# Gated convolution and pooling encoder with routed expert feed-forward layers

A Trainium2 kernel in Tile, and a series of changes to it. Each change is traced through the code, then its result is given.

A loop of 24 trips projects normalised rows through `w_in` with TensorE, as high/low float32r products, and forms the gated tiles `U` and the ungated tiles `Z`. The convolution runs partly on TensorE from shifted copies that pass through `u_d` in DRAM; its output and the pooling output go to `yT_d`, where `ln_steps` normalises the convolution half in place. A second loop of segments applies the output projection, the residual, the router softmax and the top-k lists. The rows picked for 16 experts are then gathered, turned and multiplied by streamed expert weights, and a last loop adds the gated per-layer input and the final norm. Tiles come from pools with a fixed slot count per tag, and the framework derives the semaphore waits from tile accesses and slot reuse.

## The inputs

The reference program's inputs, by name, type and shape:

~~~text
x_prompt: float32 [1, 512, 1024]
x_sample: float32 [1, 1024, 1024]
p_prompt: float32 [1, 1, 512, 256]
p_sample: float32 [1, 1, 1024, 256]
norm1_g: float32 [1, 1024]
w_in: float32 [1, 1024, 1536]
conv_k: float32 [1, 31, 1, 512]
conv_b: float32 [1, 512]
conv_ln_g: float32 [1, 512]
conv_ln_b: float32 [1, 512]
pool_w: float32 [1, 4, 128, 128]
pool_scale: float32 [1, 4, 128]
w_out: float32 [1, 1024, 1024]
norm2_g: float32 [1, 1024]
w_router: float32 [1, 1024, 16]
w_gate: float32 [1, 16, 1024, 2048]
w_up: float32 [1, 16, 1024, 2048]
w_down: float32 [1, 16, 2048, 1024]
w_ple: float32 [1, 256, 1024]
w_pg: float32 [1, 1024, 1024]
b_pg: float32 [1, 1024]
final_g: float32 [1024]
~~~

## The kernel

This version passes the check below. Parts that the changes do not touch are left out, as marked.

~~~python
from contextlib import ExitStack
import concourse.bass as bass
from concourse import mybir
from concourse._compat import with_exitstack
F32 = mybir.dt.float32
F32R = mybir.dt.float32r
BF16 = mybir.dt.bfloat16
I32 = mybir.dt.int32
U32 = mybir.dt.uint32
AF = mybir.ActivationFunctionType
OP = mybir.AluOpType
AX = mybir.AxisListType
PSUM = bass.MemoryType.PSUM
SBUF = bass.MemoryType.SB
P = 128
D = 1024
KD = D // P
LP, LS = 512, 1024
T = LP + LS
CW = 512
KS = 31
NE = 16
FE = 2048
KF = FE // P
CP, CS = 64, 128
PLE = 256
EPS = 1e-6
NQ4 = 4
KP = 4 * NQ4
@with_exitstack
def encoder(ctx: ExitStack, tc, xp, xs_, pp, ps_, norm1_g, w_in, conv_k, conv_b, ln_g, ln_b, pool_w,
# ... lines 32 to 40 left out
    def rows_of(d, r0, n):
        return d["p"][r0:r0 + n, :] if r0 < LP else d["s"][r0 - LP:r0 - LP + n, :]
    def xrow(r0, n):
        return xp[0, r0:r0 + n, :] if r0 < LP else xs_[0, r0 - LP:r0 - LP + n, :]
    def prow(r0, n):
        return pp[0, 0, r0:r0 + n, :] if r0 < LP else ps_[0, 0, r0 - LP:r0 - LP + n, :]
    def yrow(r0, n):
        return yp[0, r0:r0 + n, :] if r0 < LP else ys[0, r0 - LP:r0 - LP + n, :]
# ... lines 49 to 51 left out
    def lpool(name, bufs, st=None):
        return (st or lft).enter_context(tc.tile_pool(name=name, bufs=bufs, side="left"))
    def rpool(name, bufs, st=None):
        return (st or rgt).enter_context(tc.tile_pool(name=name, bufs=bufs, side="right"))
    const = rpool("const", 1)
    small = rpool("small", 4)
    ident = const.tile([P, P], F32, name="ident")
    anti_s = const.tile([P, P], F32, name="anti_s")
    anti_p = const.tile([P, P], F32, name="anti_p")
    icnt = const.tile([P, 2, 4, 8], F32, name="icnt")
# ... lines 62 to 68 left out
    vT = const.tile([P, 32], F32, name="vT")
    kT = const.tile([P, 4, 32], F32, name="kT")
    g1T, g2T, cbT = vT[:, 0:8], vT[:, 8:16], vT[:, 16:20]
    lgT, lbT, psT = vT[:, 20:24], vT[:, 24:28], vT[:, 28:32]
    wr = const.tile([P, KD, NE], F32, name="wr")
    sel = const.tile([P, NE], F32, name="sel")
    idx_s = const.tile([P, NE], I32, name="idx_s")
    idx_p = const.tile([P, NE], I32, name="idx_p")
    idx_pp = const.tile([P, NE // 2], I32, name="idx_pp")
    gt_s = const.tile([P, NE], F32, name="gt_s")
    gt_p = const.tile([P, NE], F32, name="gt_p")
    def mm3(out, wh, wl, xh, xl, first, last):
        nc.tensor.matmul(out, wh, xh, start=first, stop=False)
        nc.tensor.matmul(out, wh, xl, start=False, stop=False)
        nc.tensor.matmul(out, wl, xh, start=False, stop=last)
    BLK = [LP, LP + 512, 0]
    OUT0 = [LP, LP + 496, 0]
    OUTN = [496, 528, 512]
    ROW = [LP + i * P for i in range(8)] + [i * P for i in range(4)]
    LN = [(0, 2), (2, 1), (3, 2), (5, 2), (7, 1), (8, 2), (10, 2)]
    ps_stack = ExitStack()
    ctx.enter_context(ps_stack)
    ps_z = ps_stack.enter_context(tc.tile_pool(name="psZ", bufs=5, space=PSUM))
    ps_ab = ExitStack()
    ctx.enter_context(ps_ab)
    ps_a = ps_ab.enter_context(tc.tile_pool(name="psA", bufs=1, space=PSUM))
    ps_m = ps_ab.enter_context(tc.tile_pool(name="psM", bufs=1, space=PSUM))
# ... lines 96 to 108 left out
    jp = a1.tile([P, P], I32, name="jp")
    nc.gpsimd.iota(jp, pattern=[[1, P]], base=0, channel_multiplier=-1)
    nc.vector.tensor_scalar(ident, jp, 0.0, None, op0=OP.is_equal)
    def newton(v, y, n, eng):
        t = small.tile([P, 4], F32, name="nw_t")[:, :n]
        for _ in range(3):
            if n == 1 and eng is nc.vector:
                eng.scalar_tensor_tensor(t, y, v, y, op0=OP.mult, op1=OP.mult)
            else:
                eng.tensor_mul(t, y, y)
                eng.tensor_mul(t, t, v)
            eng.tensor_scalar(t, t, -0.5, 1.5, op0=OP.mult, op1=OP.add)
            eng.tensor_mul(y, y, t)
    def seed(v, n):
        si = small.tile([P, 4], F32, name="nw_i")[:, :n]
        y = small.tile([P, 4], F32, name="nw_y")[:, :n]
        nc.vector.tensor_scalar(si.bitcast(I32), v.bitcast(I32), 1, None, op0=OP.logical_shift_right)
        nc.vector.tensor_scalar(y.bitcast(I32), si.bitcast(I32), -1.0, float(0x5F3759DF), op0=OP.mult, op1=OP.add)
        return y
    XR, SSQ, RS = {}, {}, {}
    def x_load(t):
        if t in (2, 3):
            if t == 2:
                XR["23"] = gp.tile([P, 2, D], F32, name="u4", bufs=1)
            XR[t] = XR["23"][:, t - 2, :]
        else:
            XR[t] = stg.tile([P, D], F32, name="st")
        nc.sync.dma_start(XR[t], xrow(ROW[t], P))
    def x_sq(t, w):
        if t % w == 0:
            SSQ["x"] = small.tile([P, 4], F32, name="xsq")
        junk = a1.tile([P, D], BF16, name="junk")
        nc.scalar.activation(junk, XR[t], AF.Square, accum_out=SSQ["x"][:, t % w:t % w + 1])
    def x_rs(t, w, eng=nc.vector):
        v = SSQ.pop("x")[:, :w]
        nc.vector.tensor_scalar(v, v, 1.0 / D, EPS, op0=OP.mult, op1=OP.add)
        y = seed(v, w)
        newton(v, y, w, eng)
        for i in range(w):
            RS[t + i] = y[:, i:i + 1]
    def x_scale(t):
        if t < 4:
            nc.vector.tensor_scalar(XR[t], XR[t], RS.pop(t), None, op0=OP.mult)
        else:
            nc.scalar.activation(XR[t], XR[t], AF.Copy, scale=RS.pop(t))
    xTh, xTl = {}, {}
    def x_T(t, between=None):
        x = XR.pop(t)
        h, i = divmod(t, 2)
        if i == 0:
            xTh[h] = xTp.tile([P, KD, 256], F32R, name="xTh")
            xTl[h] = xTp.tile([P, KD, 256], F32R, name="xTl")
        for q in range(2):
            pt = ps_z.tile([P, 4, P], F32, name="pz")
            for k in range(4):
                d = 4 * q + k
                nc.tensor.transpose(pt[:, k, :], x[:, d * P:(d + 1) * P], ident)
            oh = xTh[h][:, 4 * q:4 * q + 4, i * P:(i + 1) * P]
            nc.scalar.activation(oh, pt, AF.Copy)
            nc.vector.tensor_sub(xTl[h][:, 4 * q:4 * q + 4, i * P:(i + 1) * P], pt, oh.bitcast(F32))
            if q == 0 and between:
                between()
    WI, WRAW = {}, {}
    def wi_load(n):
        c, j = divmod(n, 3)
        if n % 4 < 2:
            WRAW[n] = lnp.tile([P, KD, P], F32, name=("lb", "sq")[n % 4])
        else:
            WRAW[n] = stg.tile([P, KD, P], F32, name="st")
        f = (4 + c, c, 8 + c)[j]
        nc.sync.dma_start(WRAW[n], w_in[0, :, f * P:(f + 1) * P].rearrange("(k p) n -> p k n", p=P))
    def wi_mul(n):
        nc.vector.tensor_mul(WRAW[n], WRAW[n], g1T[:, :, None].to_broadcast([P, KD, P]))
    def wi_hi(n):
        c, j = divmod(n, 3)
        if c not in WI:
            WI[c] = (wbig.tile([P, KD, 3 * P], F32R, name="wb"), wbig.tile([P, KD, 3 * P], F32R, name="wb"))
        nc.scalar.activation(WI[c][0][:, :, j * P:(j + 1) * P], WRAW[n], AF.Copy)
    def wi_lo(n):
        c, j = divmod(n, 3)
        w = slice(j * P, (j + 1) * P)
        nc.vector.tensor_sub(WI[c][1][:, :, w], WRAW.pop(n), WI[c][0][:, :, w].bitcast(F32))
    x_load(0)
    vraw = a1.tile([32, P], F32, name="vraw")
# ... lines 193 to 197 left out
    x_load(3)
    wi_load(2)
    wi_load(3)
    vraw2 = a1.tile([24, P], F32, name="vraw2")
    kraw = a1.tile([KS, CW], F32, name="pl")
    for src, r, n in ((norm2_g[0], 0, 8), (conv_b[0], 8, 4), (ln_g[0], 12, 4), (ln_b[0], 16, 4),
                      (pool_scale[0].rearrange("g c -> (g c)"), 20, 4)):
        nc.sync.dma_start(vraw2[r:r + n, :], src.rearrange("(r c) -> r c", c=P))
    nc.sync.dma_start(kraw, conv_k[0, :, 0, :])
    pw = gp.tile([P, 544], F32, name="ws")[:, :512].rearrange("p (g d) -> p g d", g=4)
    nc.sync.dma_start(pw, pool_w[0].rearrange("g c d -> c g d"))
    nc.sync.dma_start(wr, w_router[0].rearrange("(k p) e -> p k e", p=P))
    pv = ps_m.tile([P, 512], F32, name="pm")
    nc.tensor.transpose(pv[:, 0:8], vraw[:8, :], ident[:8, :8])
    nc.vector.tensor_copy(g1T, pv[:, 0:8])
    def params():
        pv = ps_m.tile([P, 512], F32, name="pm")
        nc.tensor.transpose(pv[:, 0:24], vraw2, ident[:24, :24])
        for c in range(4):
            nc.tensor.transpose(pv[:, 32 + 32 * c:32 + 32 * c + KS], kraw[:, c * P:(c + 1) * P], ident[:KS, :KS])
        nc.vector.tensor_copy(vT[:, 8:32], pv[:, 0:24])
        nc.vector.tensor_copy(kT[:, :, 0:KS], pv[:, 32:160].rearrange("p (c k) -> p c k", c=4)[:, :, 0:KS])
# ... lines 220 to 223 left out
    x_scale(1)
    wi_mul(0)
    x_T(0, lambda: wi_mul(1))
    wi_hi(0)
    wi_lo(0)
    x_T(1)
    wi_hi(1)
    x_sq(2, 2)
    x_sq(3, 2)
    wi_load(4)
    wi_mul(2)
    wi_lo(1)
    wi_load(5)
    wi_hi(2)
    x_rs(2, 2)
    wi_lo(2)
    wi_load(6)
    x_scale(2)
    x_scale(3)
    diag = a1.tile([P, 4, 4, NQ4, 32], F32, name="diag")
    pwh = a1.tile([P, 4, P], F32R, name="pwh")
    pwl = a1.tile([P, 4, P], F32R, name="pwl")
    KS4 = {}
    def kshift():
        pk = ps_m.tile([P, 512], F32, name="pm")
        for j in range(4):
            for sh in range(4):
                nc.tensor.matmul(pk[32 * sh:32 * sh + 32, 16 * j:16 * j + 16].rearrange("p (c q) -> p c q", c=4),
                                 ident[:, 32 * j:32 * j + 32], kT[:, :, sh:sh + 4 * NQ4 - 3:4], start=True, stop=True,
                                 skip_group_check=True)
        t = KS4["t"] = yo.tile([P, 528], F32, name="yc")
        nc.vector.tensor_copy(t[:, 0:64], pk[:, 0:64])
        nc.vector.tensor_reduce(t[:, 64:96], ident.rearrange("p (j c) -> p c j", j=4), axis=AX.X, op=OP.add)
    def diags():
        t = KS4.pop("t")
        nc.vector.tensor_mul(diag.rearrange("p j c q d -> p (j c q) d"), t[:, None, 64:96].to_broadcast([P, 64, 32]),
                             t[:, 0:64, None].to_broadcast([P, 64, 32]))
    def consts2():
        nc.scalar.activation(pwh, pw, AF.Copy)
        nc.vector.tensor_sub(pwl, pw, pwh.bitcast(F32))
    def consts3():
        jq = a1.tile([P, P], I32, name="jp")
        nc.gpsimd.iota(jq, pattern=[[1, P]], base=0, channel_multiplier=1)
        jr = a1.tile([P, P], F32, name="vraw")
# ... lines 268 to 274 left out
    uhalo = a1.tile([P, 4, 31], F32, name="uhalo")
    zhalo = a1.tile([P, 4, 24], F32, name="zhalo")
    UOFF = [15, 31, 15]
    ZOFF = [8, 24, 8]
    U, Z, PZ = {}, {}, {}
    def z_mm(b, c, h, mid, job, it):
        hh = 2 * b + h
        pz = ps_z.tile([P, 2, 256], F32, name="pz")
        wh, wl = WI[c]
        for j in (0, 1, 2):
# ... lines 285 to 288 left out
            if j == 2:
                pq = ps_z.tile([P, 2, 256], F32, name="pz")
# ... lines 291 to 299 left out
    def z_out(b, c, h):
        if h == 0:
            U[b, c] = up.tile([P, 560], F32, name="u")
            Z[b, c] = zpp.tile([P, 544], F32, name="z")
            if b in (0, 2):
                nc.vector.memset(U[b, c][:, 0:15], 0.0)
                nc.vector.memset(Z[b, c][:, 0:8], 0.0)
            else:
                nc.vector.tensor_copy(U[b, c][:, 0:31], uhalo[:, c, :])
                nc.vector.tensor_copy(Z[b, c][:, 0:24], zhalo[:, c, :])
            if b:
                nc.vector.memset(U[b, c][:, UOFF[b] + 512:UOFF[b] + 527], 0.0)
                nc.vector.memset(Z[b, c][:, ZOFF[b] + 512:ZOFF[b] + 520], 0.0)
        pz, pq = PZ.pop((b, c, h))
        sg = gp.tile([P, 256], F32, name="sg")
        nc.scalar.activation(sg, pz[:, 0, :], AF.Sigmoid)
        nc.vector.tensor_mul(U[b, c][:, UOFF[b] + h * 256:UOFF[b] + (h + 1) * 256], pz[:, 1, :], sg)
        nc.scalar.activation(Z[b, c][:, ZOFF[b] + h * 256:ZOFF[b] + (h + 1) * 256], pq[:, 0, :], AF.Copy)
        if h == 1:
            w = UOFF[b] + (527 if b else 512)
            nc.scalar.dma_start(u_d[4 * b + c, :, :w], U[b, c][:, :w])
        if b == 0 and h == 1:
            nc.scalar.activation(uhalo[:, c, :], U[b, c][:, 15 + 481:15 + 512], AF.Copy)
            nc.scalar.activation(zhalo[:, c, :], Z[b, c][:, 8 + 488:8 + 512], AF.Copy)
    PT, ACC, PL, U4 = {}, {}, {}, {}
    CUT_V = (KP, KP + 7, KP + 11, KS)
    def cut(n, bank, room):
        m = min(n, 512)
        return [(0, bank[:, :m])] + ([(m, room[:, :n - m])] if m < n else [])
    def u_shift(b, c):
        w = min(OUTN[b], 512) + KP - 4
        U4[b, c] = gp.tile([P, 4, 524], F32, name="u4", bufs=1)
        for sh in range(4):
            nc.sync.dma_start(U4[b, c][32 * sh:32 * sh + 32, :, :w],
                              u_d[4 * b + c, :, sh:sh + w].rearrange("(j p) t -> p j t", j=4))
    def taps_pe(b, c):
        u = U4.pop((b, c))
        m = min(OUTN[b], 512)
        pt = PT[b, c] = ps_z.tile([P, 512], F32, name="pz")
        for q in range(NQ4):
            for j in range(4):
                nc.tensor.matmul(pt[32 * j:32 * j + 32, :m], diag[:, j, c, q, :], u[:, j, 4 * q:4 * q + m],
                                 start=(q == 0), stop=(q == NQ4 - 1), skip_group_check=True)
    def taps_out(b, c):
        m = min(OUTN[b], 512)
        pt = PT[b, c]
        yc = PT[b, c] = yo.tile([P, 528], F32, name="yc")
        nc.scalar.activation(yc[:, :m], pt[:, :m], AF.Identity, bias=cbT[:, c:c + 1])
    def taps(b, c, part):
        n = OUTN[b]
# ... lines 350 to 360 left out
    def conv0(b, c):
# ... lines 362 to 366 left out
        for j in range(c + 1):
            m -= 1 << j
            s2 = gp.tile([P, 544], F32, name="ws")
            nc.gpsimd.tensor_add(s2[:, :m], s[:, 0:m], s[:, (1 << j):(1 << j) + m])
            s = s2
        ACC[b, c] = ps_a.tile([P, 1024], F32, name="acc")
        taps(b, c, 0)
        o = 8 - hf
        pl = a1.tile([P, 528], F32, name="pl")
        nc.vector.scalar_tensor_tensor(pl[:, :n], s[:, o:o + n], 1.0 / w, z[:, 8:8 + n],
                                       op0=OP.mult, op1=OP.subtract)
        if b != 1:
            e = small.tile([P, 8], F32, name="edge")
            nc.vector.tensor_mul(e[:, :hf], s[:, o:o + hf], icnt[:, 0, c, :hf])
            nc.vector.tensor_sub(pl[:, :hf], e[:, :hf], z[:, 8:8 + hf])
        if b != 0 and hf > 1:
            e = small.tile([P, 8], F32, name="edge")
# ... lines 384 to 387 left out
    def conv1(b, c):
        n = OUTN[b]
        pl = PL[b, c]
        plh = a1.tile([P, 528], F32R, name="plh")
        pll = a1.tile([P, 528], F32R, name="pll")
        nc.scalar.activation(plh[:, :n], pl[:, :n], AF.Copy)
        nc.vector.tensor_sub(pll[:, :n], pl[:, :n], plh[:, :n].bitcast(F32))
        PL[b, c] = (plh, pll)
        taps_out(b, c)
        taps(b, c, 1)
    def conv2(b, c):
        taps(b, c, 2)
    def conv_out(b, c):
        n = OUTN[b]
        yc = PT.pop((b, c))
        acc = ACC.pop((b, c))
        m = min(n, 512)
        nc.vector.tensor_add(yc[:, :m], acc[:, :m], yc[:, :m])
        if n > m:
            nc.vector.tensor_scalar(yc[:, m:n], acc[:, m:n], cbT[:, c:c + 1], None, op0=OP.add)
        nc.gpsimd.dma_start(yT_d[c, :, OUT0[b]:OUT0[b] + n], yc[:, :n])
    def pool_mm(b, c, room=None):
        plh, pll = PL.pop((b, c))
        yq = gp.tile([P, 544], F32, name="ws")
        n = OUTN[b]
        pm = ps_m.tile([P, 512], F32, name="pm")
        parts = cut(n, pm, room)
        for o, out in parts:
            m = out.shape[-1]
            mm3(out, pwh[:, c, :], pwl[:, c, :], plh[:, o:o + m], pll[:, o:o + m], True, True)
        for o, out in parts:
            nc.scalar.activation(yq[:, o:o + out.shape[-1]], out, AF.Copy, scale=psT[:, c:c + 1])
        nc.scalar.dma_start(yT_d[4 + c, :, OUT0[b]:OUT0[b] + n], yq[:, :n])
    def ln_steps(q):
        t0, nt = LN[q]
        r0, n = ROW[t0], nt * P
        lb = lnp.tile([P, 4, 256], F32, name="lb")
        src = yT_d[0:4, :, r0:r0 + n].rearrange("k p t -> p k t")
        nc.sync.dma_start(lb[:, :, :n], src)
        yield
        xn = lnp.tile([P, 1024], F32, name="sq")
        st = small.tile([P, 2, 8], F32, name="ln_st")
        for t in range(nt):
            px = ps_z.tile([P, 512], F32, name="pz")
            for c in range(4):
                nc.tensor.transpose(px[:, c * P:(c + 1) * P], lb[:, c, t * P:(t + 1) * P], ident)
            nc.scalar.activation(xn[:, t * 512:(t + 1) * 512], px, AF.Copy)
            nc.vector.bn_stats(st[:, t, 2:8], xn[:, t * 512:(t + 1) * 512])
        for t in range(nt):
            nc.vector.bn_aggr(st[:, t, 0:2], st[:, t, 2:8])
        yield
        v = small.tile([P, 2], F32, name="ln_v")[:, :nt]
        nc.vector.tensor_scalar(v, st[:, :nt, 1], EPS, None, op0=OP.add)
        r = seed(v, nt)
        newton(v, r, nt, nc.gpsimd)
        nb = small.tile([P, 2], F32, name="ln_nb")[:, :nt]
        nc.gpsimd.tensor_mul(nb, st[:, :nt, 0], r)
        nc.gpsimd.tensor_scalar(nb, nb, -1.0, 0.0, op0=OP.mult, op1=OP.add)
        yield
        for t in range(nt):
            x = xn[:, t * 512:(t + 1) * 512]
            nc.scalar.activation(x, x, AF.Identity, scale=r[:, t:t + 1], bias=nb[:, t:t + 1])
        yield
        po = [ps_z.tile([P, 2, 256], F32, name="pz") for _ in range(2)]
        for c in range(4):
            for t in range(nt):
                nc.tensor.transpose(po[c // 2][:, c % 2, t * P:(t + 1) * P],
                                    xn[:, t * 512 + c * P:t * 512 + (c + 1) * P], ident)
        sg = xn.rearrange("p (c t) -> p c t", c=4)
        for c in range(4):
            x = po[c // 2][:, c % 2, :n]
            nc.scalar.activation(sg[:, c, :n], x, AF.Sigmoid, scale=lgT[:, c:c + 1], bias=lbT[:, c:c + 1])
            nc.scalar.activation(lb[:, c, :n], x, AF.Identity, scale=lgT[:, c:c + 1], bias=lbT[:, c:c + 1])
            if c == 1:
                yield
        nc.vector.tensor_mul(lb[:, :, :n], lb[:, :, :n], sg[:, :, :n])
        nc.gpsimd.dma_start(src, lb[:, :, :n])
        yield
    YR = {}
    def y_load(h):
        r0 = ROW[2 * h]
        YR[h] = [stg.tile([P, 4, 256], F32, name="st") for _ in range(2)]
        for j, t in enumerate(YR[h]):
            nc.sync.dma_start(t, yT_d[4 * j:4 * j + 4, :, r0:r0 + 256].rearrange("k p t -> p k t"))
    def y_prep(h):
        xTh[6 + h] = xTp.tile([P, KD, 256], F32R, name="xTh")
        xTl[6 + h] = xTp.tile([P, KD, 256], F32R, name="xTl")
        for j, t in enumerate(YR.pop(h)):
            a, l = xTh[6 + h][:, 4 * j:4 * j + 4, :], xTl[6 + h][:, 4 * j:4 * j + 4, :]
            nc.scalar.activation(a, t, AF.Copy)
            nc.vector.tensor_sub(l, t, a.bitcast(F32))
    WO, WOR = {}, {}
    def wo_load(k):
        WOR[k] = stg.tile([P, D], F32, name="st")
        nc.sync.dma_start(WOR[k], w_out[0, k * P:(k + 1) * P, :])
    def wo_split(k):
        if k % 3 == 0:
            WO[k // 3] = (wbig.tile([P, 3, D], F32R, name="wb"), wbig.tile([P, 3, D], F32R, name="wb"))
        h, l = WO[k // 3][0][:, k % 3, :], WO[k // 3][1][:, k % 3, :]
        r = WOR.pop(k)
        nc.scalar.activation(h, r, AF.Copy)
        nc.vector.tensor_sub(l, r, h.bitcast(F32))
    LATER = (4, 5, 6, 7, 10, 11)
    X, O, HT, LG, PR, RR = {}, {}, {}, {}, {}, {}
    rows = []
    def row(j):
        return rows[j // 3][:, j % 3, :]
    def h2_row(i):
        return row(4 + i % 2)
    def w_load(i):
        X[i] = row(i % 4)
        nc.sync.dma_start(X[i], xrow(ROW[i], P))
    def w_mm(i, n, part):
        h, tt = divmod(i, 2)
        yh, yl = xTh[6 + h], xTl[6 + h]
        if part == 0:
            O[i, n] = ps_z.tile([P, 512], F32, name="pz")
# ... lines 505 to 512 left out
    def x1_half(i, n):
        c = slice(n * 512, (n + 1) * 512)
        nc.vector.tensor_add(X[i][:, c], X[i][:, c], O.pop((i, n)))
    def x1_sq(i, c=slice(0, D)):
        if i not in SSQ:
            SSQ[i] = small.tile([P, 2], F32, name="ssq")
        nc.scalar.activation(h2_row(i)[:, c], X[i][:, c], AF.Square, accum_out=SSQ[i][:, c.start // 512:c.start // 512 + 1])
        if c.stop == D:
            nc.sync.dma_start(rows_of(acc_d, ROW[i], P), X[i])
    def x1_rs(i):
        v = small.tile([P, 1], F32, name="rr_v")
# ... lines 524 to 529 left out
        r = small.tile([P, 1], F32, name="rr")
        nc.gpsimd.tensor_copy(r, y)
        RR[i] = r
    def x1_T(i, n):
        if n == 0:
            HT[i] = htp.tile([P, KD, P], F32, name="x1T")
        pt = ps_t.tile([P, 4, P], F32, name="pt")
        for k in range(4):
            d = 4 * n + k
            nc.tensor.transpose(pt[:, k, :], X[i][:, d * P:(d + 1) * P], ident)
        nc.scalar.activation(HT[i][:, 4 * n:4 * n + 4, :], pt, AF.Copy)
    def h2_out(i):
        h2 = h2_row(i)
        nc.scalar.activation(h2, X.pop(i), AF.Copy, scale=RR[i])
        nc.sync.dma_start(rows_of(h2_d, ROW[i], P), h2)
    def route(i):
        ht = HT.pop(i)
        if not LG:
            LG["t"] = ps_s.tile([P, 512], F32, name="sm")
# ... lines 549 to 557 left out
    def route_sum(i):
        LG[i] = LG["t"][:, i % 4 * NE:(i % 4 + 1) * NE]
        nc.tensor.matmul(LG[i], LG.pop((i, "p")), sel, start=True, stop=True)
    def softmax(i):
        pl, r = LG.pop(i), RR[i]
        nm = small.tile([P, 1], F32, name="nm")
        nc.vector.tensor_reduce(nm, pl, axis=AX.X, op=OP.max, negate=True)
        nc.vector.tensor_mul(nm, nm, r)
        pr = prb[:, i % 2, 32:48] if i in LATER else small.tile([P, NE], F32, name="pr")
        sm = small.tile([P, 1], F32, name="sum")
        nc.scalar.activation(pr, pl, AF.Exp, bias=nm, scale=r, accum_out=sm)
        nc.vector.reciprocal(sm, sm)
        nc.vector.tensor_scalar(pr, pr, sm, None, op0=OP.mult)
        PR[i] = pr
    def probs_T(i):
        pr = PR.pop(i)
        pt = ps_t.tile([P, 512], F32, name="pt")
# ... lines 575 to 594 left out
    SA = {}
    def merge_T(key, f):
        pt = ps_t.tile([P, 512], F32, name="pt")
        for v in range(2):
            nc.tensor.transpose(pt[:, v * 48:(v + 1) * 48], f[:, v, :], ident[:48, :48])
        SA[key] = small.tile([P, 2, 48], F32, name="mrg")
        nc.vector.tensor_copy(SA[key], pt[:, :96].rearrange("p (v n) -> p v n", v=2))
    def merge(key, split, anti, gt, ix):
        sa = SA.pop(key)
        pr = ps_t.tile([P, 512], F32, name="pt")
# ... lines 605 to 607 left out
        m = small.tile([P, NE], F32, name="mrm")
        d = small.tile([P, NE], F32, name="mrd")
# ... lines 610 to 615 left out
    XG = {}
    def gather(e, parts="sp"):
        if e >= NE:
            return
        for g, ix in (("s", idx_s[:, e:e + 1]), ("p", idx_pp[:, e // 2:e // 2 + 1])):
            if g in parts and (g == "s" or e % 2 == 0):
                XG[e, g] = xep.tile([P, D], F32, name="xg_" + g)
                nc.gpsimd.indirect_dma_start(out=XG[e, g], out_offset=None, in_=h2_d[g],
                                             in_offset=bass.IndirectOffsetOnAxis(ap=ix, axis=0))
    def pair_idx():
        nc.vector.tensor_copy(idx_pp[:CP, :], idx_p[:CP, 0::2])
        nc.vector.tensor_copy(idx_pp[CP:, :], idx_p[CP:, 1::2])
    XT = {}
    XW = CP + CS + CP
    def own(e):
        return (0, CP, 0) if e % 2 == 0 else (CP, 0, CS)
    def turn(e, q, psum):
        if e >= NE:
            return
        if q == 0:
            if e % 2 == 0:
                XT[e] = (xep.tile([P, KD, 2, XW], F32R, name="xTe"), xep.tile([P, KD, XW], BF16, name="xTb"))
# ... lines 638 to 649 left out
        for j, k in enumerate(ks):
            nc.scalar.activation(xT[:, k, 0, cols], pt[:, j, cols], AF.Copy, scale=g2T[:, k:k + 1])
            nc.vector.scalar_tensor_tensor(xT[:, k, 1, cols], pt[:, j, cols], g2T[:, k:k + 1],
                                           xT[:, k, 0, cols].bitcast(F32), op0=OP.mult, op1=OP.subtract)
        xh, o = xT[:, 2 * q:2 * q + 2, 0, cols].bitcast(F32), xb[:, 2 * q:2 * q + 2, cols]
        if e == 0:
            nc.gpsimd.tensor_copy(o, xh)
        else:
            nc.scalar.activation(o, xh, AF.Copy)
        if q == 3:
            XG.pop((e, "s"))
            XG.pop((e, "p"), None)
            gather(e + 1)
    def turn0(q):
        turn(0, q, lambda: ps_t.tile([P, 512], F32, name="pt").rearrange("p (j c) -> p j c", j=2))
    YL, YP = [20, 22], [23]
    LN_AT = {}
    lns = [ln_steps(q) for q in range(len(LN))]
    for q, steps in enumerate(((48, 46, 49, 53, 55, 56),
                               (77, 58, 63, 68, 74, 76),
                               (80, 80, 79, 81, 87, 84),
                               (89, 91, 91, 95))):
        for w in steps:
            LN_AT.setdefault((w // 4, "sabe"[w % 4]), []).append(lns[q])
    def ln_at(it, w):
        for g in LN_AT.get((it, w), []):
            next(g)
    for it in range(24):
        b, r = divmod(it, 8)
        c, h = divmod(r, 2)
        if it >= 1:
            z_out((it - 1) // 8, (it - 1) % 8 // 2, (it - 1) % 2)
        if it >= 4 and it % 2 == 0:
            conv2((it - 4) // 8, (it - 4) % 8 // 2)
        ln_at(it, "s")
        if b < 2:
# ... lines 686 to 689 left out
            if r in (2, 4):
# ... lines 691 to 697 left out
        if it in YP:
            y_prep(YP.index(it))
        if 16 <= it <= 16 + 4 and (it - 16) % 2 == 0:
            for k in range(3 * (it - 16) // 2, min(KD, 3 * (it - 16) // 2 + 3)):
                wo_load(k)
        if 18 <= it <= 18 + 4 and (it - 18) % 2 == 0:
            for k in range(3 * (it - 18) // 2, min(KD, 3 * (it - 18) // 2 + 3)):
                wo_split(k)
# ... lines 706 to 708 left out
        if it == 0:
            mid[2, 4] = lambda: (x_T(2), x_T(3))
        elif r == 0:
            mid[2] = lambda: (x_T(4 * b + 2), x_T(4 * b + 3))
        elif r == 7 and b < 2:
            mid[2] = lambda: (x_T(t0), x_T(t0 + 1))
        pj = ((m - 1) // 4, (m - 1) % 4)
        if it >= 2 and part == 0:
            mid[1] = lambda: u_shift(*job)
        z_mm(b, c, h, mid, job if it >= 3 and part == 1 else None, it)
        if it >= 4 and part == 0:
            conv_out(*pj)
        if it >= 2 and part == 0:
            conv0(*job)
        if it >= 3 and part == 1:
            if b < 2 and r == 5:
                x_rs(4 * b + 4, 4)
            conv1(*job)
        if it >= 4 and part == 0:
            pool_mm(*pj, PZ[b, c, h][1][:, 1, 16:32])
        ns = {0: (3, 4), 1: (5, 6), 2: (7, 10), 3: (11, 8), 4: (9,)}.get(it, ())
        for n in ns[:1]:
            wi_mul(n)
            wi_hi(n)
        for n in ns[1:]:
            wi_mul(n)
            wi_hi(n)
        for n in ns:
            wi_lo(n)
            if n + 4 < 12:
                wi_load(n + 4)
        if b < 2 and r == 3:
            x_load(4 * b + 6)
            x_load(4 * b + 7)
# ... lines 743 to 763 left out
    NU = len(units)
    QS = [(u, q) for u in range(NU) for q in range(4)]
    NQ = len(QS)
    RAW, HL = {}, {}
    def load(u, pieces=range(4)):
# ... lines 769 to 771 left out
        if 0 in pieces:
            RAW[u] = rawp.tile([P, KF, 512] if down else [P, KD, D], F32, name="raw")
# ... lines 774 to 778 left out
    def split_hi(qi):
# ... lines 780 to 792 left out
        h = hlp.tile(shape, F32R, name="wh")
        nc.scalar.activation(h, src, AF.Copy)
        HL[qi] = (h, src, shape)
    def split_lo(qi):
# ... lines 797 to 800 left out
        l = hlp2.tile(shape, BF16, name="wl")
# ... lines 802 to 808 left out
    def ple_load():
        nonlocal pep
        lf2.close()
        pep = rpool("pe", 1, rp)
        WPL["r"] = pep.tile([P, 2, D], F32, name="wp")
        nc.sync.dma_start(WPL["r"], w_ple[0].rearrange("(k p) n -> p k n", p=P))
        WPL["p"] = xep.tile([P, 12, PLE], F32, name="xTe")
        nc.sync.dma_start(WPL["p"][:, 0:4, :], pp[0, 0].rearrange("(t p) c -> p t c", p=P))
        nc.sync.dma_start(WPL["p"][:, 4:12, :], ps_[0, 0].rearrange("(t p) c -> p t c", p=P))
    def ple_split():
        WPL["h"] = pep.tile([P, 2, D], F32R, name="wph")
        WPL["l"] = pep.tile([P, 2, D], F32R, name="wpl")
        nc.scalar.activation(WPL["h"], WPL["r"], AF.Copy)
        nc.gpsimd.tensor_sub(WPL["l"], WPL["r"], WPL["h"].bitcast(F32))
        WPL["o"] = pep.tile([P, 2, D], F32, name="wp")
    def ple_T(i):
        pt = ps_t.tile([P, 4, P], F32, name="pt")
        for k in range(2):
            nc.tensor.transpose(pt[:, k, :], WPL["p"][:, i, k * P:(k + 1) * P], ident)
        ph = pep.tile([P, 2, P], F32R, name="ph", bufs=3)
        pl = pep.tile([P, 2, P], F32R, name="pl", bufs=3)
        nc.scalar.activation(ph, pt[:, 0:2, :], AF.Copy)
        px = WPL["p"][:, i, :].rearrange("p (k t) -> p k t", k=2)
        nc.scalar.activation(px, pt[:, 0:2, :], AF.Copy)
        nc.gpsimd.tensor_sub(pl, px, ph.bitcast(F32))
        PT2[i] = (ph, pl)
    def ple_mm(i, n):
        ph, pl = PT2[i]
        c = slice(n * 512, (n + 1) * 512)
        o = PT2[i, n] = ps_z.tile([P, 512], F32, name="pz")
        for k in range(2):
            nc.tensor.matmul(o, ph[:, k, :], WPL["h"][:, k, c], start=(k == 0), stop=False)
            nc.tensor.matmul(o, pl[:, k, :], WPL["h"][:, k, c], start=False, stop=False)
            nc.tensor.matmul(o, ph[:, k, :], WPL["l"][:, k, c], start=False, stop=(k == 1))
    def ple_out(i):
        ot = WPL["o"][:, i % 2, :]
        for n in range(2):
            nc.scalar.activation(ot[:, n * 512:(n + 1) * 512], PT2.pop((i, n)), AF.Copy)
        nc.sync.dma_start(ple_d[i * P:(i + 1) * P, :], ot)
    AT = {}
    def at(g, f, *a):
        AT.setdefault(g, []).append((f, a))
    rb, rp = ExitStack(), ExitStack()
    def open_b():
        nonlocal ps_t, ps_s, htp, tkp, xep, prb, prS, prP
        ra.close()
        ps_ab.close()
        ps_t = ps_ab.enter_context(tc.tile_pool(name="psT", bufs=2, space=PSUM))
        ps_s = ps_ab.enter_context(tc.tile_pool(name="psS", bufs=1, space=PSUM))
        xep = rpool("xe", 1)
        rgt.enter_context(rb)
        htp = rpool("ht", 2, rb)
        tkp = rpool("tk", 1, rb)
        rgt.enter_context(rp)
        prb = tkp.tile([P, 2, 48], F32, name="prb")
        prS = tkp.tile([48, 512], F32, name="prS")
        prP = tkp.tile([48, 256], F32, name="prP")
        nc.gpsimd.memset(prb, 0.0)
        nc.gpsimd.memset(prS, 0.0)
        nc.gpsimd.memset(prP, 0.0)
    LISTS = []
    def list_add(name):
        pr, cap = (prS, CS) if name == "s" else (prP, CP)
        f = tkp.tile([48, 2, P], F32, name="f" + name)
        ind = tkp.tile([48, P], U32, name="i" + name)
        LISTS.append((topk_steps(pr, f, ind, cap), name))
        FL[name] = f
    FL = {}
    credit = [0.0]
    def topk(budget, seg):
        credit[0] = credit[0] + budget if LISTS else 0.0
        while credit[0] > 0 and LISTS:
            g, name = LISTS[0]
            cost = next(g, None)
            if cost is not None:
                credit[0] -= cost
                continue
            LISTS.pop(0)
            if name == "s":
                at(seg + 1, merge_T, "s", FL["s"])
                at(seg + 2, merge, "s", 512, anti_s, gt_s, idx_s)
                at(seg + 2, gather, 0, "s")
            else:
                at(seg + 1, merge_T, "p", FL["p"])
                at(seg + 2, merge, "p", 256, anti_p, gt_p, idx_p)
                at(seg + 2, pair_idx)
                at(seg + 2, gather, 0, "p")
    def weights():
        nonlocal hlp, hlp2, rawp
        lft.close()
        hlp = lpool("hl", 4)
        hlp2 = lpool("hl2", 6)
        rawp = lpool("raw", 2)
    OB = 14
    for i in range(12):
# ... lines 904 to 923 left out
        at(t + 5 if i not in (7, 11) else a + 7 + i // 11, probs_T, i)
# ... lines 925 to 928 left out
    for g, f, a in ((-1, conv_out, (2, 2)), (-1, u_shift, (2, 3)), (4, taps_pe, (2, 3)), (0, conv0, (2, 3)), (5, pool_mm, (2, 2)),
# ... lines 930 to 935 left out
                    (68, turn0, (0,)), (69, turn0, (1,)), (68, turn0, (2,)), (70, turn0, (3,))):
# ... lines 937 to 944 left out
    for q in range(8):
        at((52, 58, 55, 52, 62, 64, 68, 97)[q], load, q // 4, (q % 4,))
# ... lines 947 to 949 left out
    rows += [wbig.tile([P, 3, D], F32, name="wb") for _ in range(2)]
    for i in range(4):
        w_load(i)
    seg = -1
    while seg < 72 or LISTS or seg <= max(AT, default=0):
        if 0 <= seg < 48:
            w_mm(seg // 4, seg % 4 // 2, seg % 2)
        elif 48 <= seg < 72:
            ple_mm(*divmod(seg - 48, 2))
        for f, a in AT.pop(seg, []):
            f(*a)
        topk(2.35 if seg < 48 else 1.25, seg)
        seg += 1
    ps_ab.close()
    ps_stack.close()
    rp.close()
    rb.close()
    X2, XTT = {}, {}
    xtp = None
    def t_T(i, q, pt):
        for k in range(4):
            d = 4 * q + k
            nc.tensor.transpose(pt[:, k, :], X2[i][:, d * P:(d + 1) * P], ident)
    def t_split(i, q, pt):
        if xtp is None:
            if "x" not in XTT:
                XTT["x"] = (xep.tile([P, 2, 2, 4, P], F32R, name="xTe"), xep.tile([P, 2, 4, P], BF16, name="xTb"))
            XTT[i, q] = h, l, b = XTT["x"][0][:, i, 0], XTT["x"][0][:, i, 1], XTT["x"][1][:, i]
        else:
            XTT[i, q] = h, l, b = (xtp.tile([P, 4, P], F32R, name="x2h"), xtp.tile([P, 4, P], F32R, name="x2l"),
                                   xtp.tile([P, 4, P], BF16, name="x2b"))
# ... lines 981 to 983 left out
    def x2_load(i, c):
        X2[i] = rx[:, 2 * (i % 8):2 * (i % 8) + 2, :].rearrange("p a b -> p (a b)")
        nc.sync.dma_start(X2[i][:, c], rows_of(acc_d, ROW[i], P)[:, c])
    with ExitStack() as sc:
        hep = rpool("he", 1, sc)
        ev = rpool("ev", 2, sc)
        ev1 = rpool("ev1", 1, sc)
        ps_g = sc.enter_context(tc.tile_pool(name="psG", bufs=2, space=PSUM))
        ps_d = sc.enter_context(tc.tile_pool(name="psD", bufs=1, space=PSUM))
        hT = None
        sil = None
        S = Pp = None
        def gu_mm(e, qi):
            h, l = HL.pop(qi)
            xT, xb = XT[e]
            pg = ps_g.tile([P, 2, 512], F32, name="pg")
# ... lines 1000 to 1009 left out
        WL = []
        def h_cols(e):
            return (128, 0) if e % 2 == 0 else (0, 128)
        def down_mm(e, hf, q, qi):
            nonlocal S, Pp
            h, l = HL.pop(qi)
            if hf == 0 and q == 0:
                S = ps_d.tile([P, 2, 512], F32, name="S")
                Pp = ps_d.tile([P, 2, 512], F32, name="Pp")
            _, so, po = own(e)
            hs, hp = h_cols(e)
            nk = 2 if e < NE - 1 else 4
            k0 = nk * q + (8 * hf if e < NE - 1 else 0)
            cs = (0, 1) if e < NE - 1 else (hf,)
            def rhs(w, i, n):
                return w[:, i, (n - cs[0]) * 512:(n - cs[0] + 1) * 512]
# ... lines 1026 to 1047 left out
        LA = 3
        def gu_out(kind, e, hf, q, pg, between):
            nonlocal hT, sil
            f0 = 8 * hf + 2 * q
            t = ev.tile([P, 2, 192], F32, name="t")
            nc.scalar.activation(t, pg[:, :, 192:384], AF.Copy)
            nc.vector.tensor_add(t, pg[:, :, 0:192], t)
            sg = ev.tile([P, 2, 192], F32, name="sg")
            if kind == "g":
                between()
                if q == 0:
                    sil = ev1.tile([P, KD, 192], F32, name="sil")
                nc.scalar.activation(sg, t, AF.Sigmoid)
                nc.vector.tensor_mul(sil[:, 2 * q:2 * q + 2, :], t, sg)
            else:
                if hf == 0 and q == 0:
                    hT = (hep.tile([P, KF, 384], F32R, name="hT"), hep.tile([P, KF, 192], BF16, name="hTb"))
# ... lines 1065 to 1077 left out
        YT = []
        def down_out(e, hf, q, between):
# ... lines 1080 to 1082 left out
            if hf == 0 or e < NE - 1:
                YE[0] = ev1.tile([P, D], F32, name="ye_s")
                YE[1] = ev1.tile([CP, D], F32, name="ye_p")
# ... lines 1086 to 1088 left out
            for n in cs:
                t = ev1.tile([CP, 512], F32, name="yt")
# ... lines 1091 to 1098 left out
        YE = {}
        late = None
        for qi in range(NQ - 4):
# ... lines 1102 to 1111 left out
            elif kind == "d":
                if qi == NQ - 5:
                    pt = ps_g.tile([P, 2, 512], F32, name="pg")
# ... lines 1115 to 1125 left out
            if qi == NQ - 6:
                rx = rawp.tile([P, KF, 512], F32, name="raw")
                for i in range(2):
                    x2_load(i, slice(0, 512))
            if kind == "d" and 1 <= 4 * hf + q <= 4:
                turn(e + 1, 4 * hf + q - 1, lambda: ps_g.tile([P, 2, 512], F32, name="pg"))
# ... lines 1132 to 1137 left out
    with ExitStack() as sd:
# ... lines 1139 to 1142 left out
        ps_o = sd.enter_context(tc.tile_pool(name="psO2", bufs=4, space=PSUM))
        ps_t = sd.enter_context(tc.tile_pool(name="psT3", bufs=4, space=PSUM))
        PL, DONE, O = {}, [], {}
        def t_load(i):
            if i < 12:
                x2_load(i, slice(0, D))
        def p_load(i):
            if i < 12:
                PL[i] = rows.tile([P, D], F32, name="pl2")
                nc.sync.dma_start(PL[i], ple_d[ROW[i]:ROW[i] + P, :])
        def t_turn(i, qs):
            if i < 12:
                for q in qs:
                    pt = ps_t.tile([P, 4, P], F32, name="pt3")
                    t_T(i, q, pt)
                    t_split(i, q, pt)
        def t_mm(i, n, c, ks):
            if ks[0] == 0:
                O[i, n] = ps_o.tile([P, 512], F32, name="po2")[:, :c.stop - c.start]
# ... lines 1162 to 1166 left out
            for k in ks:
                nc.tensor.matmul(O[i, n], XTT[i, k // 4][2][:, k % 4, :], HL[qp + k // 2][1][:, k % 2, c],
                                 start=False, stop=(k == KD - 1))
        def t_out(i, x2, r):
            if i < 10:
                nc.vector.scalar_tensor_tensor(x2, x2, r, fg, op0=OP.mult, op1=OP.mult)
            else:
                nc.scalar.activation(x2, x2, AF.Copy, scale=r)
            nc.sync.dma_start(yrow(ROW[i], P), x2)
        for i in range(2):
            x2_load(i, slice(512, D))
        bpg = cst.tile([P, D], F32, name="bpg")
        fg = cst.tile([P, D], F32, name="fg")
        nc.sync.dma_start(bpg, bass.AP(tensor=b_pg.tensor, offset=b_pg.offset, ap=[[0, P], [1, D]]))
        p_load(0)
        nc.sync.dma_start(fg, bass.AP(tensor=final_g.tensor, offset=final_g.offset, ap=[[0, P], [1, D]]))
        for ks in ((0, 1), (2, 3)):
            for i in range(2):
# ... lines 1185 to 1188 left out
        for i in range(12):
            t_load(i + 2)
            p_load(i + 1)
            x2, pl = X2.pop(i), PL.pop(i)
            cuts = [0, 512, 1024] if i < 11 else [0, 512, 768, 1024]
            ssq = small.tile([P, 3], F32, name="ssq2")
            for n in range(len(cuts) - 1):
# ... lines 1196 to 1201 left out
                g = tmp.tile([P, 512], F32, name="g")[:, :m]
                nc.vector.tensor_add(g, o, bpg[:, c])
                nc.scalar.activation(g, g, AF.Sigmoid)
                nc.vector.tensor_mul(g, g, pl[:, c])
                nc.vector.tensor_add(x2[:, c], x2[:, c], g)
                nc.scalar.activation(g, x2[:, c], AF.Square, accum_out=ssq[:, n:n + 1])
                if i == 11:
                    nc.gpsimd.tensor_mul(x2[:, c], x2[:, c], fg[:, c])
                if DONE and n == 2 * (i == 11):
                    t_out(*DONE.pop())
            v = small.tile([P, 1], F32, name="ssq")
            nc.vector.tensor_reduce(v, ssq[:, :len(cuts) - 1], axis=AX.X, op=OP.add)
            nc.vector.tensor_scalar(v, v, 1.0 / D, EPS, op0=OP.mult, op1=OP.add)
            r = seed(v, 1)
            newton(v, r, 1, nc.gpsimd if i < 11 else nc.vector)
            if i < 11:
                DONE.append((i, x2, r))
                if i == 10:
                    nc.gpsimd.tensor_mul(x2, x2, fg)
            else:
                nc.scalar.activation(x2[:, 0:512], x2[:, 0:512], AF.Copy, scale=r)
                nc.vector.tensor_scalar(x2[:, 512:], x2[:, 512:], r, None, op0=OP.mult)
                nc.scalar.dma_start(yrow(ROW[i], P)[:, 0:512], x2[:, 0:512])
                nc.sync.dma_start(yrow(ROW[i], P)[:, 512:], x2[:, 512:])
_INS = ["x_prompt", "x_sample", "p_prompt", "p_sample", "norm1_g", "w_in", "conv_k", "conv_b", "conv_ln_g",
        "conv_ln_b", "pool_w", "pool_scale", "w_out", "norm2_g", "w_router", "w_gate", "w_up", "w_down",
        "w_ple", "w_pg", "b_pg", "final_g"]
_OUTS = [((1, LP, D), "float32"), ((1, LS, D), "float32")]
def kernel(**inputs):
# ... lines 1231 to 1237 left out
    for name in _INS:
        a = _np.ascontiguousarray(inputs[name])
        arrays[f"in_{name}_dram"] = a
        args.append(nc.dram_tensor(f"in_{name}_dram", a.shape, _mybir.dt.from_np(a.dtype), kind="ExternalInput").ap())
    for i, (shape, dtype) in enumerate(_OUTS):
        dt = _mybir.dt.from_np(_np.dtype(dtype))
        args.append(nc.dram_tensor(f"out_{i}_dram", shape, dt, kind="ExternalOutput").ap())
# ... lines 1245 to 1249 left out
~~~

## The check

Each version is built for the chip and then run in the instruction-level simulator with its race detector on. The run must end, and the outputs must be finite and agree with the reference within bounds. A version can fail by a data race (a PSUM bank conflict among them), a semaphore race, a deadlock, NaN or inf, wrong values, a read of memory that it has not written, or a refusal by the build. The simulator fills memory that was never written with NaN and refuses most reads of bytes that still belong to an earlier tile. Tile gives a tile its slot at its first write; tiles of one tag take their slots in the order in which the code first writes them, while other ready work may be reordered; a deadlock over slots is found when the kernel is built.

## Change 1, to the kernel above

This one passes the check and is taken as given; a later change starts from it.

~~~diff
--- before.py
+++ after.py
@@ -317,7 +317,7 @@
         nc.scalar.activation(Z[b, c][:, ZOFF[b] + h * 256:ZOFF[b] + (h + 1) * 256], pq[:, 0, :], AF.Copy)
         if h == 1:
             w = UOFF[b] + (527 if b else 512)
-            nc.scalar.dma_start(u_d[4 * b + c, :, :w], U[b, c][:, :w])
+            nc.sync.dma_start(u_d[4 * b + c, :, :w], U[b, c][:, :w])
         if b == 0 and h == 1:
             nc.scalar.activation(uhalo[:, c, :], U[b, c][:, 15 + 481:15 + 512], AF.Copy)
             nc.scalar.activation(zhalo[:, c, :], Z[b, c][:, 8 + 488:8 + 512], AF.Copy)
@@ -417,7 +417,7 @@
             mm3(out, pwh[:, c, :], pwl[:, c, :], plh[:, o:o + m], pll[:, o:o + m], True, True)
         for o, out in parts:
             nc.scalar.activation(yq[:, o:o + out.shape[-1]], out, AF.Copy, scale=psT[:, c:c + 1])
-        nc.scalar.dma_start(yT_d[4 + c, :, OUT0[b]:OUT0[b] + n], yq[:, :n])
+        nc.sync.dma_start(yT_d[4 + c, :, OUT0[b]:OUT0[b] + n], yq[:, :n])
     def ln_steps(q):
         t0, nt = LN[q]
         r0, n = ROW[t0], nt * P
@@ -461,7 +461,7 @@
             if c == 1:
                 yield
         nc.vector.tensor_mul(lb[:, :, :n], lb[:, :, :n], sg[:, :, :n])
-        nc.gpsimd.dma_start(src, lb[:, :, :n])
+        nc.sync.dma_start(src, lb[:, :, :n])
         yield
     YR = {}
     def y_load(h):
~~~

## Change 2, on top of change 1

~~~diff
--- before.py
+++ after.py
@@ -405,7 +405,7 @@
         nc.vector.tensor_add(yc[:, :m], acc[:, :m], yc[:, :m])
         if n > m:
             nc.vector.tensor_scalar(yc[:, m:n], acc[:, m:n], cbT[:, c:c + 1], None, op0=OP.add)
-        nc.gpsimd.dma_start(yT_d[c, :, OUT0[b]:OUT0[b] + n], yc[:, :n])
+        nc.sync.dma_start(yT_d[c, :, OUT0[b]:OUT0[b] + n], yc[:, :n])
     def pool_mm(b, c, room=None):
         plh, pll = PL.pop((b, c))
         yq = gp.tile([P, 544], F32, name="ws")
~~~

The change moves the `yT_d` store in `conv_out` from the `nc.gpsimd` queue to `nc.sync`, which already carries the `u_d`, `pool_mm` and `ln_steps` stores. Two things are to be checked: whether no `nc.sync` DMA ahead of this store needs the `yc` slot it releases, and whether the `ln_steps` loads of `yT_d` wait for every `conv_out` store covering their rows.

`yc` tiles are first written by `kshift` and `taps_out`, on VectorE and ScalarE; the sync loads of the trips fill `u4`, `st`, `lb` and `sq` tiles. `u_shift` hangs on the convolution: `u4` has `bufs=1` and is read by `taps_pe`, which fills `PT[b, c]` before `taps_out` takes a `yc`. In an even trip `u_shift(*job)` is issued inside `z_mm`, and `conv_out(*pj)` follows for the previous piece, whose `yc` `conv1` wrote one trip earlier. The next `yc` is written by the next trip's `conv1`. No sync DMA ahead of the store needs the slot it frees.

`conv_out` covers rows 512 to 1007, 1008 to 1535 and 0 to 511 for b = 0, 1, 2. `conv2(0, 3)` runs in trip 10 and `conv2(1, 3)` in trip 18, each followed by its `conv_out`. Items 0 to 3 load at steps 46, 58, 79 and 89: trips 11, 14, 19 and 22. Item 2, rows 896 to 1151, needs eight stores, all issued by trip 18. The change moves no call, so items 4 to 6, whose calls are in lines left out, keep their place after the stores.

The framework's read-after-write wait on `yT_d` is on completion, which the Trainium skill's "DMA: Bandwidth & Descriptors" requires.

Verdict: it passes the check.

Result: the version passed the check.

## Change 3, to the kernel above

~~~diff
--- before.py
+++ after.py
@@ -317,7 +317,7 @@
         nc.scalar.activation(Z[b, c][:, ZOFF[b] + h * 256:ZOFF[b] + (h + 1) * 256], pq[:, 0, :], AF.Copy)
         if h == 1:
             w = UOFF[b] + (527 if b else 512)
-            nc.scalar.dma_start(u_d[4 * b + c, :, :w], U[b, c][:, :w])
+            nc.sync.dma_start(u_d[4 * b + c, :, :w], U[b, c][:, :w])
         if b == 0 and h == 1:
             nc.scalar.activation(uhalo[:, c, :], U[b, c][:, 15 + 481:15 + 512], AF.Copy)
             nc.scalar.activation(zhalo[:, c, :], Z[b, c][:, 8 + 488:8 + 512], AF.Copy)
@@ -405,7 +405,7 @@
         nc.vector.tensor_add(yc[:, :m], acc[:, :m], yc[:, :m])
         if n > m:
             nc.vector.tensor_scalar(yc[:, m:n], acc[:, m:n], cbT[:, c:c + 1], None, op0=OP.add)
-        nc.gpsimd.dma_start(yT_d[c, :, OUT0[b]:OUT0[b] + n], yc[:, :n])
+        nc.sync.dma_start(yT_d[c, :, OUT0[b]:OUT0[b] + n], yc[:, :n])
     def pool_mm(b, c, room=None):
         plh, pll = PL.pop((b, c))
         yq = gp.tile([P, 544], F32, name="ws")
~~~

The change moves the `u_d` store in `z_out` from `nc.scalar` to `nc.sync`, and the `yT_d` store in `conv_out` from `nc.gpsimd` to `nc.sync`. Two things are to be checked: whether the order of stores and loads on `nc.sync` leaves no circular wait over the `u`, `u4` and `yc` slots, and whether `u_shift` reads `u_d` only after the matching store has landed.

In trip 4 the sync queue takes the `u_d` store of `z_out(0, 1, 1)`, then four `u_shift` loads, then the `conv_out` store of the previous piece. The first reads `U[0, 1]`, begun in trip 3 and finished by this call's `tensor_mul`. The loads need that store and the single `u4` slot (`bufs=1`), read last by the previous piece's `taps_pe`, which precedes `taps_out` in trip 3. The third reads the `yc` that `taps_out` wrote in trip 3. The next `U` and the next `yc` are first written in trip 5. Each wait points to earlier code, so no circle forms.

The index `4 * b + c` takes 12 values, each stored once. Stores of 527, 558 and 542 columns for b = 0, 1, 2 cover loads ending before columns 511, 527 and 527. `z_out` opens a trip, ahead of `z_mm` and its `mid[1]` callback; the call `z_out(2, 3, 1)` is in lines left out, but the kernel above passes, so it comes ahead of `u_shift` for (2, 3) in segment -1, and the change moves neither call.

The framework makes each load wait for the store's completion semaphore, the ordering that the Trainium skill's "DMA: Bandwidth & Descriptors" demands even on one queue.

Verdict: it passes the check.

Result: the version passed the check.

## Change 4, on top of change 2

~~~diff
--- before.py
+++ after.py
@@ -223,7 +223,7 @@
     x_scale(0)
     x_scale(1)
     wi_mul(0)
-    x_T(0, lambda: wi_mul(1))
+    x_T(0)
     wi_hi(0)
     wi_lo(0)
     x_T(1)
@@ -687,6 +687,8 @@
             if r == 1:
                 x_load(t0)
                 x_load(t0 + 1)
+                if it == 1:
+                    wi_load(10)
             if r in (2, 4):
                 x_sq(t0 + 2 * (r // 4), 4)
                 x_sq(t0 + 2 * (r // 4) + 1, 4)
~~~

The change drops the `wi_mul(1)` callback from `x_T(0)` and adds a `wi_load(10)` call after the two `x_load` calls at `it == 1`. Two things are to be checked: whether `WRAW[1]` is multiplied by `g1T` before `wi_hi(1)` and `wi_lo(1)` read it, and whether the `st` slots of `stg` serve every `wi_load(10)` call together with the surrounding `x_load` tiles.

`wi_mul(n)` multiplies `WRAW[n]` in place by `g1T`, the gain of the first norm, before `wi_hi(n)` and `wi_lo(n)` split it. `x_scale` gives the rows only their reciprocal root mean square, so the gain must enter through the weights. In the version it starts from, the callback of `x_T(0)` supplied that factor for piece 1. Here the callback is gone, and `wi_hi(1)` and `wi_lo(1)` split `WRAW[1]` with one factor of `g1T` fewer.

Piece 1 is `divmod(1, 3)`, c = 0 and j = 1, the columns `P` to `2 * P` of `WI[0]`. All three blocks use `WI[0]`, so the gated product for c = 0 is wrong in `U[0, 0]`, `U[1, 0]` and `U[2, 0]`. The layer norm over 512 convolution channels spreads this to every row of both outputs.

Piece 10 has 10 % 4 = 2, an `st` tile. The call at `it == 1` is followed in that trip by another, after `wi_lo(6)`; both copy columns 384 to 511 of `w_in`. `WRAW[10]` ends bound to the second tile, the one trip 2 reads. The first, unread, frees its slot after its own DMA. That load alters no value; the missing gain does.

Verdict: it gives wrong values.

Result: the version gave wrong values.

~~~text
output 0 (1, 512, 1024): relative error 6.403e-01 (under 2e-2 is asked for); farthest at (0, 19, 387): 76.59111785888672 for -66.52163696289062
output 1 (1, 1024, 1024): relative error 6.591e-01 (under 2e-2 is asked for); farthest at (0, 299, 187): 68.9301528930664 for -48.41824722290039
~~~
